# A change to a kernel

A Trainium2 kernel in raw Bass. Each change is traced through the code before it is run; then its result is given, and at the end why.

## The inputs

From the reference program:

~~~python
D_MODEL = 1024
BATCH = 1
SEQ = 2048
DEPTH = 1
POOL_WIDTH = D_MODEL // 2
POOL_WINDOWS = (2, 4, 8, 16)
N_POOL_GROUPS = len(POOL_WINDOWS)
POOL_GROUP = POOL_WIDTH // N_POOL_GROUPS
N_HEADS = 8
HEAD_DIM = 64
ATTN_WIDTH = N_HEADS * HEAD_DIM
Q_BLOCK = 128
IN_WIDTH = 2 * POOL_WIDTH + 4 * ATTN_WIDTH + 2 * D_MODEL
RMS_EPS = 1e-6
kernel_name = "hybrid_pool_stickbreak_gated"
_drawn_inputs = setup_inputs
def setup_inputs(seed: int = 0) -> dict:
    key = jax.random.key(seed)
    ks = jax.random.split(key, 11)
    f32 = jnp.float32
    x = jax.random.normal(ks[0], (BATCH, SEQ, D_MODEL), f32)
    norm_g = 1.0 + 0.05 * jax.random.normal(ks[1], (DEPTH, D_MODEL), f32)
    w_in = jax.random.normal(ks[2], (DEPTH, D_MODEL, IN_WIDTH), f32) * D_MODEL ** -0.5
    b_gate = 0.01 * jax.random.normal(ks[3], (DEPTH, 2 * D_MODEL), f32)
    pool_w = jax.random.normal(ks[4], (DEPTH, N_POOL_GROUPS, POOL_GROUP, POOL_GROUP), f32) * POOL_GROUP ** -0.5
    pool_scale = 1.0 + 0.1 * jax.random.normal(ks[5], (DEPTH, POOL_WIDTH), f32)
    w_pool_up = jax.random.normal(ks[6], (DEPTH, POOL_WIDTH, D_MODEL), f32) * POOL_WIDTH ** -0.5
    w_attn_up = jax.random.normal(ks[7], (DEPTH, ATTN_WIDTH, D_MODEL), f32) * ATTN_WIDTH ** -0.5
    w_out = jax.random.normal(ks[8], (DEPTH, D_MODEL, D_MODEL), f32) * D_MODEL ** -0.5
    final_g = 1.0 + 0.05 * jax.random.normal(ks[9], (D_MODEL,), f32)
    return {"x": x, "norm_g": norm_g, "w_in": w_in, "b_gate": b_gate, "pool_w": pool_w,
            "pool_scale": pool_scale, "w_pool_up": w_pool_up, "w_attn_up": w_attn_up,
            "w_out": w_out, "final_g": final_g}
def setup_inputs(seed=0):
    import zlib
    import numpy as np
    out = dict(_drawn_inputs(seed))
    spreads = {}
    factors = {'b_gate': 45.241}
    for name, (base, spread) in spreads.items():
        noise = np.random.default_rng([zlib.crc32(name.encode()), seed]).standard_normal(out[name].shape)
        drawn = base * np.exp(spread * noise) if base else spread * noise
        out[name] = __import__('jax').numpy.asarray(drawn.astype(out[name].dtype))
    for name, factor in factors.items():
        out[name] = (out[name] * factor).astype(out[name].dtype)
    return out
~~~

## The kernel

This version passes the check below. Parts that the changes do not touch are left out, as marked.

~~~python
from contextlib import ExitStack
import concourse.bass as bass
from concourse import mybir
F32 = mybir.dt.float32
F32R = mybir.dt.float32r
ALU = mybir.AluOpType
ACT = mybir.ActivationFunctionType
P = 128
SEQ = 2048
D = 1024
KT = D // P
TT = SEQ // P
CH = 512
NC = SEQ // CH
HD = 64
HEADS = 8
PAIRS = HEADS // 2
AW = HEADS * HD
# ... lines 19 to 23 left out
DMA = 16
POOL_ORDER = (3, 2, 1, 0)
S_U, S_ZP, S_Q, S_K, S_ZA, S_G = 0, 4, 8, 12, 20, 24
class Arena:
    def __init__(self, nc, at, end):
        self.nc, self.at, self.end = nc, at, end
# ... lines 30 to 41 left out
def strip_product(pe, out, w_hi, w_lo, hT_hi, hT_lo, tok):
    for k in range(KT):
        last = split3(pe, out, w_hi[:, k, :], w_lo[:, k, :], hT_hi[:, k, tok], hT_lo[:, k, tok], k == 0, k == KT - 1)
    return last
def weight_pieces():
    arrival = [0, 2, 1, 3]
    for m in range(KT):
# ... lines 49 to 54 stand in the diff
        self.up, self.w_out, self.y, self.za_d = (w_pool_up, w_attn_up), w_out, (yp_d, at_d), za_d
        self.y_lo = [at("y_lo0", 0, [P, AW // P, CH], F32R), at("y_lo1", 3, [P, AW // P, CH], F32R)]
        self.z_raw = at("z_raw", 1, [P, 2, CH], F32)
        self.row = at("row", 2, [P, 2, D], F32)
        self.raw = self.row[:, :, :].rearrange("p a (b n) -> p (a b) n", n=CH)
        self.raw_in = [sem(f"s4_raw_in{i}") for i in range(self.SLOTS)]
        self.y_in = [sem(f"s4_y_in{b}") for b in range(2)]
        self.z_in = [sem(f"s4_z_in{i}") for i in range(2)]
        self.arrival = weight_pieces()
# ... lines 64 to 78 left out
def build(nc, x, norm_gT, w_strips, w_v, b_gateT, pool_w, pool_scaleT, w_pool_up, w_attn_up, w_out,
# ... lines 80 to 82 left out
    qk_d = scratch("qk_scratch", [2 * PAIRS, P, SEQ])
    v_d = scratch("v_scratch", [SEQ, AW])
    mix_d = scratch("mix_scratch", [PAIRS, P, SEQ])
    yp_d = scratch("y_pool_scratch", [PAIRS, P, SEQ])
    za_d = scratch("z_attn_scratch", [PAIRS, P, SEQ])
    at_d = scratch("attn_scratch", [PAIRS, P, SEQ])
    gate_d = scratch("gate_scratch", [4 * PAIRS, P, SEQ])
    with ExitStack() as ctx:
        def sem(name):
            return ctx.enter_context(nc.semaphore(name))
# ... lines 93 to 96 left out
        ident = fixed("ident", [P, P])
# ... lines 98 to 103 left out
        staging = fixed("staging", [P, 2, CH])
# ... lines 105 to 108 left out
        w_parts = fixed("w_parts", [P, 2, 2, KT, P], F32R)
        w_hi, w_lo = w_parts[:, :, 0, :, :], w_parts[:, :, 1, :, :]
        free_at = fixed.at
        stored1, stored2, stored3, y_stored = ([sem(f"{n}{i}") for i in range(2)] for n in (
            "s1_v_stored", "s2_stored", "s3_res_stored", "s3_y_stored"))
# ... lines 114 to 128 stand in the diff
           w_lo, x, norm_gT, w_v, b_gateT, pool_scaleT, first_strip, v_d, v_out, v_stored):
    wv_hi = sb("wv_hi", [P, KT, AW], F32R)
    wv_lo = sb("wv_lo", [P, KT, AW], F32R)
    xt = sb("xt", [P, 2, D])
    xn = sb("xn", [P, 2, D])
    scaled = sb("scaled", [P, 2, CH])
    stat = sb("stat", [P, TT, 8])
# ... lines 136 to 139 left out
    const_in, ident_done = sem("s1_const_in"), sem("s1_ident_done")
# ... lines 141 to 147 left out
    hi_done, lo_done = sem("s1_hi"), sem("s1_lo")
    v_done, v_copied = sem("s1_v_done"), sem("s1_v_copied")
    with nc.Block() as block:
# ... lines 151 to 178 left out
        def _(pool):
# ... lines 180 to 187 left out
            for t in range(TT):
                for hb in range(2):
# ... lines 190 to 192 left out
                    pool.tensor_tensor(hT_lo[:, k, t * P:(t + 1) * P],
                                       scaled[:, hb, :].rearrange("p (k n) -> p k n", k=4),
                                       hT_hi[:, k, t * P:(t + 1) * P].bitcast(F32),
                                       ALU.subtract).then_inc(lo_done, 1)
# ... lines 197 to 201 left out
        def _(act):
            def part_hi(t):
                for hb in range(2):
                    n = 2 * t + hb
                    act.wait_ge(scaled_done, n + 1)
# ... lines 207 to 212 stand in the diff
                    act.wait_ge(transposed, 2 * (t - 1))
                act.activation(xn[:, t % 2, :], xt[:, t % 2, :], ACT.Square,
                               accum_out=stat[:, t, 0:1]).then_inc(squared, 1)
# ... lines 216 to 218 left out
                act.activation(stat[:, t, 3:4], stat[:, t, 2:3], ACT.Sqrt).then_inc(rooted, 1)
# ... lines 220 to 285 left out
        def _(pe):
            def transpose_tile(t):
                pe.wait_ge(normed, t + 1)
                for hb in range(2):
                    if t >= 2:
                        pe.wait_ge(scaled_done, 2 * (t - 2) + hb + 1)
                    for k in range(4):
                        last = pe.transpose(psum[:, 2 * (t % 2) + hb, k * P:(k + 1) * P],
# ... lines 294 to 306 stand in the diff
            pe.wait_ge(ident_done, 2)
# ... lines 308 to 314 stand in the diff
                    transpose_tile(t + 2)
                project_v(t)
            pe.wait_ge(strip_lo, 1)
# ... lines 318 to 324 stand in the diff
    sums = [sb(f"sums{i}", [P, W]) for i in range(2)]
    pooled = sb("pooled", [P, SEQ])
    pl_hi = sb("pl_hi", [P, SEQ], F32R)
    pl_lo = sb("pl_lo", [P, SEQ], F32R)
    pw = sb("pw", [P, G, P])
# ... lines 330 to 333 left out
    UM, QM = G, 2 * PAIRS
    raw_in, hi_done, lo_done = sem("s2_w_in"), sem("s2_w_hi"), sem("s2_w_lo")
# ... lines 336 to 339 left out
    zeroed, level, pool_hi, pool_lo = sem("s2_zeroed"), sem("s2_level"), sem("s2_pool_hi"), sem("s2_pool_lo")
    levels = {g: WINDOWS[g].bit_length() - 1 for g in range(G)}
    first_level = {}
    at = 0
# ... lines 344 to 348 left out
    def use_of_strip(j, c):
        return 4 * (G - 1) + c if isinstance(j, int) and j == 0 else j * 4 + 4 * G + c
    with nc.Block() as block:
        @block.sync
        def _(sp):
# ... lines 354 to 377 left out
            for c in range(NC):
                put(qk_d[1, :, c * CH:(c + 1) * CH], use_of_strip(1, c), c % 2)
            with sp.Fori(1, QM // 2 - 1) as p:
                for r in range(2):
                    load(p * 2 + (S_Q + 2 + r), p * 2 + (UM + 2 + r))
                    for c in range(NC):
# ... lines 384 to 389 stand in the diff
            act.wait_ge(raw_in, n * DMA + DMA)
# ... lines 391 to 394 left out
        def _(act):
            def take_staging(use, slot):
                if not isinstance(use, int) or use >= 2:
                    act.wait_ge(stored[slot], (use - slot) * (DMA // 2))
                else:
                    act.wait_ge(stored_before[slot], DMA * TT // 2)
            def copy_u(j):
                for c in range(NC):
                    act.wait_ge(proj_done, 4 * j + c + 1)
                    if j >= 2 and c == 0:
                        act.wait_ge(level, first_level[order[j - 2]] + levels[order[j - 2]] + 2)
# ... lines 406 to 445 left out
        def _(pool):
            def weights_lo(n, slot):
                pool.wait_ge(hi_done, n + 1)
                pool.tensor_tensor(w_lo[:, slot, :, :], w_raw[:, :, :], w_hi[:, slot, :, :].bitcast(F32),
                                   ALU.subtract).then_inc(lo_done, 1)
# ... lines 451 to 497 left out
        def _(pe):
# ... lines 499 to 524 left out
            def free_strip(j):
                def wait(c):
# ... lines 527 to 532 left out
                    else:
                        pe.wait_ge(staged, use_of_strip(j, c - 2) + 1)
# ... lines 535 to 547 left out
            pe.wait_ge(lo_done, UM + QM + 1)
            pe.wait_ge(staged, use_of_strip(QM - 1, 2) + 1)
            strip_product(pe, psum[:, 0, :], w_hi[:, 0, :, :], w_lo[:, 0, :, :], hT_hi, hT_lo, slice(0, CH))
def attention_items():
# ... lines 552 to 558 stand in the diff
    LOAD = 4
    STRIPS = 6
    GROUPS = STRIPS * NC
    MM = 3 * KT
    ROWS = 2 * TT
    AHEAD = 2
    ROW_OF = {}
    for n, it in enumerate(ITEMS):
        if it[5]:
            ROW_OF[n] = len(ROW_OF)
    row_at = [sum(1 for m in ROW_OF if m < n) for n in range(NI)]
# ... lines 570 to 575 stand in the diff
        return max(n for n, it in enumerate(ITEMS) if test(it))
    kv_units = [(e, c, last_item(lambda it: it[0] == 1 - e and it[2] == c) - (NI if e == 0 else 0))
                for e in range(2) for c in reversed(range(NC))]
    k_step = [before + 1 for _e, _c, before in kv_units]
    v_step = [before + AV_LAG + 1 for _e, _c, before in kv_units]
    QN = 4
    q_units = [(e, r) for e in range(2) for r in reversed(range(TT // 2))]
    def q_last(u):
# ... lines 584 to 597 stand in the diff
    keep = sb("keep", [P, 2, CH + 1])
    beta = sb("beta", [P, 4, CH])
    left = sb("left", [P, 2, CH + 1])
    wt = sb("wt", [P, 2, 4, 2, P], F32R)
    half_sum = sb("half_sum", [P, 2 * P])
    row_sum = sb("row_sum", [P, 2 * P])
    mix_t = sb("mix_t", [P, CH])
# ... lines 605 to 613 stand in the diff
    keep_done, beta_done = sem("s3_keep"), sem("s3_beta")
    scanned, weights = sem("s3_scanned"), sem("s3_weights")
# ... lines 616 to 621 left out
    def event(pair, per, n):
        p, o = pair
        return p * per + (o * per + n + 1)
# ... lines 625 to 634 left out
    def placed(p, s, prev, own, nxt):
        def here(step):
            if s < 0:
                return (p, 0) if step == s else None
            for there, offset in ((own, 0), (prev, -1), (nxt, 1)):
                if there and step == s - offset * NI:
# ... lines 641 to 646 stand in the diff
        return psum[:, 4 + n % 2, :]
    def bank_o(row):
        return psum[:, 6 + row % 2, 0:2 * P]
    before_in_all = 4 * (len(WINDOWS) + 2 * PAIRS) // 2 * DMA
    with nc.Block() as block:
        @block.sync
        def _(sp):
            def hold(s, value):
                if not isinstance(value, int) or value > 0:
                    sp.wait_ge(s, value)
                    sp.sem_inc(sp_tick, 1)
# ... lines 658 to 680 stand in the diff
                strip = p + (o + (S_ZP, S_ZA)[j]) if j < 2 else p * 4 + (o * 4 + S_G + j - 2)
                sp.dma_start(w_raw[:, :, :], w_strips[strip]).then_inc(w_in, DMA)
            def load_mix(pair, c):
                hold(yp_done, event(pair, NC, c - 1))
                sp.dma_start(mix_t[:, :], mix_d[pair[0] + pair[1], :, c * CH:(c + 1) * CH]).then_inc(mix_in, DMA)
            def store_result(pair, k):
                p, o = pair
                j, c = divmod(k, NC)
                cols = slice(c * CH, (c + 1) * CH)
# ... lines 690 to 698 left out
                sp.dma_start(dst, res[:, k % 2, :]).then_inc(res_stored[k % 2], DMA)
# ... lines 700 to 705 left out
            def open_stage4(s):
                pair, tok = (PAIRS - 1, 0), slice(SEQ - CH, SEQ)
                if s == fin[5 * NC - 1] + 2:
                    sp.wait_ge(proj_done, event(pair, GROUPS, 5 * NC - 1))
                    sp.wait_ge(w_lo_done, event(pair, STRIPS, STRIPS - 1))
                    for i in range(2):
                        sp.wait_ge(res_stored[i], event(pair, GROUPS // 2, NC - 1) * DMA)
# ... lines 713 to 719 left out
                if s == q_step[NQ - 1] + 1:
                    past_first_chunk = last_item(lambda it: it[2] > 0)
                    sp.wait_ge(scored, event(pair, NI, past_first_chunk))
                    sp.wait_ge(q_lo, event(pair, NQ, NQ - 1))
                    sp.wait_ge(y_stored[0], event(pair, 4, 2) * DMA)
                    opening.load_y(sp, 1, tok)
            def walk(p, steps, prev, own, nxt):
                for s in steps:
                    here = placed(p, s, prev, own, nxt)
                    if own and not prev and s == 0:
                        for i in range(2):
                            sp.wait_ge(stored_before[i], before_in_all)
# ... lines 732 to 743 stand in the diff
                            if not (s < 0 and j == 0):
                                load_w(pair, j)
                    for c in range(NC):
# ... lines 747 to 753 stand in the diff
                            if pair := here(n + AV_LAG + 2):
                                store_y(pair, n)
# ... lines 756 to 758 left out
        def _(pe):
            def projections(p, have):
                for j in range(STRIPS):
                    pe.wait_ge(w_lo_done, event((p, 0), STRIPS, j))
                    for c in range(NC):
                        k = j * NC + c
                        if k < have:
                            continue
                        if 2 <= k < 2 * NC + 2:
                            pe.wait_ge(silu_done, event((p, 0), 2 * NC, k - 2))
                        else:
                            wait(pe, act_out, event((p, 0), GROUPS, k - 2))
                        tok = slice(c * CH, (c + 1) * CH)
                        for kt in range(KT):
                            hi, lo = w_hi[:, j % 2, kt, :], w_lo[:, j % 2, kt, :]
                            o = psum[:, k % 2, :]
                            pe.matmul(o, hi, hT_hi[:, kt, tok], start=kt == 0, stop=False)
                            yield
                            pe.matmul(o, hi, hT_lo[:, kt, tok], start=False, stop=False)
                            yield
                            last = pe.matmul(o, lo, hT_hi[:, kt, tok], start=False, stop=kt == KT - 1)
                            if kt == KT - 1:
                                last.then_inc(proj_done, 1)
                            yield
            def score(pair, n):
# ... lines 784 to 788 left out
                cols = slice(i % 2 * P, i % 2 * P + P)
# ... lines 790 to 796 left out
            def turn(pair, n):
                w = ITEMS[n][3]
                pe.wait_ge(weights, event(pair, NI, n))
                wait(pe, wt_lo_done, event(pair, NI, n - 2))
# ... lines 801 to 804 left out
            def weigh(pair, n):
                e, i, c, w, first, final = ITEMS[n]
                row = row_at[n]
                pe.wait_ge(wt_lo_done, event(pair, NI, n))
# ... lines 809 to 813 left out
                                     wt[:, n % 2, j, :, :].rearrange("p a q -> p (a q)"),
                                     start=first and j == 0, stop=final and j == w // P - 1)
# ... lines 816 to 844 stand in the diff
            def split_k(pair, u):
                _e, c, before = kv_units[u]
                act.wait_ge(k_in[u % 2], event(pair, NK // 2, u // 2) * (2 * DMA))
                wait(act, scored, event(pair, NI, before))
                act.activation(km[:, c * CH:(c + 1) * CH], k_raw[:, u % 2, :], ACT.Copy).then_inc(k_hi, 1)
            def split_v(pair, u):
                _e, c, before = kv_units[u]
                act.wait_ge(v_in[u % 2], event(pair, NK // 2, u // 2) * DMA)
                wait(act, weighed, event(pair, NI, before))
                act.activation(vm[:, 4 * c:4 * c + 4, 0:HD], v_raw[:, u % 2, :, :], ACT.Copy).then_inc(v_hi, 1)
            def split_q(pair, u):
                act.wait_ge(q_in[u % 2], event(pair, NQ // 2, u // 2) * (2 * DMA))
                wait(act, scored, event(pair, NI, q_before[u]))
                act.activation(qm_hi[:, u % QN, :], q_raw[:, u % 2, :], ACT.Copy).then_inc(q_hi, 1)
            def split_w(pair, j):
                act.wait_ge(w_in, event(pair, STRIPS, j) * DMA)
                wait(act, proj_done, event(pair, GROUPS, NC * (j - 2) + NC - 1))
# ... lines 862 to 883 left out
            def result(pair, k):
                act.wait_ge(proj_done, event(pair, GROUPS, k))
                if k < 2 and isinstance(pair[0], int) and sum(pair) == 0:
                    act.wait_ge(stored_before[k % 2], before_in_all)
                wait(act, res_stored[k % 2], event(pair, GROUPS // 2, k // 2 - 1), DMA)
                if k < 2 * NC:
                    act.activation(res[:, k % 2, :], psum[:, k % 2, :], ACT.Sigmoid).then_inc(act_out, 1)
# ... lines 891 to 895 left out
            def fetch_bias(pair):
                wait(act, act_out, event(pair, GROUPS, -1))
# ... lines 898 to 900 left out
            def walk(p, steps, prev, own, nxt):
                for s in steps:
                    here = placed(p, s, prev, own, nxt)
                    for u in range(NK):
                        if pair := here(k_step[u]):
                            split_k(pair, u)
                        if pair := here(v_step[u]):
                            split_v(pair, u)
                    for u in range(NQ):
                        if pair := here(q_step[u]):
                            split_q(pair, u)
                    for j in range(STRIPS):
                        if pair := here(w_step[j]):
                            if not (s < 0 and j == 0):
                                split_w(pair, j)
                    if pair := here(BIAS_STEP):
                        fetch_bias(pair)
                    for n in range(NI):
                        if pair := here(n):
                            sigmoids(pair, n)
                    for n in range(NI):
                        if pair := here(n + T_LAG):
                            high_part(pair, n)
                    for n in ROW_OF:
# ... lines 925 to 933 stand in the diff
        def _(dve):
            def scan(pair, n):
# ... lines 936 to 939 left out
                else:
                    dve.wait_ge(scanned, event(pair, NI, n - 1))
                    a = CH - ITEMS[n - 1][3]
                    carry = left[:, (n - 1) % 2, a:a + 1]
                dve.wait_ge(keep_done, event(pair, NI, n))
                k = keep[:, n % 2, span][:, ::-1]
                dve.tensor_tensor_scan(left[:, n % 2, span][:, ::-1], k, k, carry,
                                       ALU.mult, ALU.bypass).then_inc(scanned, 1)
            def weight(pair, n):
                w = ITEMS[n][3]
                dve.wait_ge(beta_done, event(pair, NI, n))
                dve.wait_ge(scanned, event(pair, NI, n))
# ... lines 952 to 970 left out
            def walk(p, steps, prev, own, nxt):
                for s in steps:
                    here = placed(p, s, prev, own, nxt)
# ... lines 974 to 991 left out
        def _(pool):
# ... lines 993 to 1016 left out
            def finish_row(pair, n):
# ... lines 1018 to 1021 left out
                if i % 4 == 3:
                    wait(pool, y_stored[u % 2], event(pair, 4, u // 2 - 1), DMA)
# ... lines 1024 to 1029 left out
            def walk(p, steps, prev, own, nxt):
                before.clear()
                for s in steps:
                    here = placed(p, s, prev, own, nxt)
                    for u in range(NK):
                        if pair := here(k_step[u]):
                            low_k(pair, u)
                        if pair := here(v_step[u]):
                            low_v(pair, u)
                    for u in range(NQ):
                        if pair := here(q_step[u]):
                            low_q(pair, u)
                    for n in ROW_OF:
                        if pair := here(n + AV_LAG + 1):
                            finish_row(pair, n)
                    for c in range(NC):
                        if pair := here(fin[c] + 1):
# ... lines 1047 to 1058 left out
def stage4(nc, sem, psum, sb, sb_y, sb_end, x, gate_d, final_g, out, res_stored, y_stored, opening):
# ... lines 1060 to 1067 left out
    m_hi = sb_end("m_hi", [P, KT, CH], F32R)
    m_lo = sb_end("m_lo", [P, KT, CH], F32R)
    fg = sb_end("fg", [P, D])
    st = sb_end("st4", [P, 2, 8])
    UP, SLOTS, EARLY = 2 * KT, opening.SLOTS, opening.EARLY
# ... lines 1073 to 1079 stand in the diff
    z_done = sem("s4_z_done")
# ... lines 1081 to 1089 left out
    squared, mean, rooted, newton, scaled = (sem(f"s4_{n}") for n in ("squared", "mean", "rooted", "newton", "scaled"))
    finished = sem("s4_finished")
    stored = [sem(f"s4_stored{i}") for i in range(2)]
    NM, NT = KT, CH // P
    def event(c, per, n):
        assert n >= -per
        return c * per + (per + n + 1)
    def tokens(c, t=0, n=CH):
        return bass.ds(c * -CH + ((NC - 1) * CH + t * P), n)
    def piece(i):
        n, slot = arrival[i], raw[:, i % SLOTS, :]
        if n < UP:
            m, b = divmod(n, 2)
            cols = slice(m * P, (m + 1) * P)
            return up_hi[b][:, :, cols], up_lo[b][:, :, cols], slot.rearrange("p (k n) -> p k n", n=P)
        k, h = divmod(n - UP, 2)
        half = slice(h * CH, (h + 1) * CH)
        return wo_hi[:, k, half], wo_lo[:, k, half], slot
    with nc.Block() as block:
        @block.sync
        def _(sp):
            def load_weights(a, b):
                for i in range(a, b):
                    if i >= SLOTS:
                        sp.wait_ge(raw_lo, i - SLOTS + 1)
                    opening.load_piece(sp, i)
# ... lines 1116 to 1121 left out
            def load_gates(c, m):
                sp.wait_ge(m_lo_done, event(c, NM, m - 2))
                for b in range(2):
                    sp.dma_start(gate[:, m % 2 * 2 + b, :], gate_d[b * KT + m, :, tokens(c)]).then_inc(g_in[m % 2], DMA)
# ... lines 1126 to 1128 left out
            def store(c, t):
# ... lines 1130 to 1155 left out
            for i in range(2):
                sp.wait_ge(res_stored[i], PAIRS * 6 * NC // 2 * DMA)
                sp.wait_ge(y_stored[i], PAIRS * 4 * DMA)
            load_gates(0, 0)
            load_z(0, 2)
            load_weights(4, 5)
# ... lines 1162 to 1173 stand in the diff
                for m in range(2, NM):
                    load_gates(c, m)
                finish(c, True)
            for m in range(2, NM):
                load_gates(NC - 1, m)
# ... lines 1179 to 1182 left out
        def _(pe):
            for s, n in ((up_done[0], NM), (up_done[1], NM), (out_done, 2 * NT)):
                pe.sem_inc(s, n)
            def up(c, m, b):
                pe.wait_ge(raw_lo, arrival.index(2 * m + b) + 1)
                pe.wait_ge(gated, event(c, 2 * NM, 2 * m + b - 4))
                for k in range(UK):
                    if m == 0 and k * YN[b] % UK == 0:
                        pe.wait_ge(y_lo_done[b], event(c, YN[b], k * YN[b] // UK))
                    cols = slice(m * P, (m + 1) * P)
# ... lines 1193 to 1195 left out
            def project(c, t, h, ks):
                n = 2 * t + h
                cols, tok = slice(h * CH, (h + 1) * CH), slice(t * P, (t + 1) * P)
# ... lines 1199 to 1218 left out
        def _(act):
            for s, n in ((y_hi_done[0], YN[0]), (y_hi_done[1], YN[1]), (m_hi_done, NM), (squared, NT), (rooted, NT)):
                act.sem_inc(s, n)
            def split_weights(a, b):
                for i in range(a, b):
                    act.wait_ge(raw_in[i % SLOTS], DMA * (i // SLOTS + 1))
                    hi, _lo, slot = piece(i)
                    act.activation(hi, slot, ACT.Copy).then_inc(raw_hi, 1)
# ... lines 1227 to 1239 left out
            def square(c, t):
                act.wait_ge(added, event(c, 2 * NT, 2 * t + 1))
# ... lines 1242 to 1244 left out
            def root(c, t):
                act.wait_ge(mean, event(c, 2 * NT, 2 * t + 1))
                act.activation(st[:, t % 2, 3:4], st[:, t % 2, 2:3], ACT.Sqrt).then_inc(rooted, 1)
# ... lines 1248 to 1255 left out
            split_weights(0, 1)
            split_y0(0)
            split_weights(1, 3)
# ... lines 1259 to 1270 stand in the diff
                    merge(c, m)
                finish(c, True)
            for m in range(NM):
# ... lines 1274 to 1276 left out
        def _(dve):
# ... lines 1278 to 1280 left out
            def weights_lo(a, b):
                for i in range(a, b):
                    dve.wait_ge(raw_hi, i + 1)
                    hi, lo, slot = piece(i)
                    dve.tensor_tensor(lo, slot, hi.bitcast(F32), ALU.subtract).then_inc(raw_lo, 1)
# ... lines 1286 to 1296 left out
            def apply_gates(c, m):
                for b in range(2):
                    g = gate[:, m % 2 * 2 + b, :]
                    dve.wait_ge(g_in[m % 2], c * (NM * DMA) + (NM + m // 2 * 2 + 2) * DMA)
                    dve.wait_ge(up_done[b], event(c, NM, m))
                    dve.tensor_tensor(g, psum[:, m % 2 * 2 + b, :], g, ALU.mult).then_inc(gated, 1)
            def finish_rows(c, t):
                s = st[:, t % 2, :]
                for h in range(2):
                    r = row[:, t % 2, h * CH:(h + 1) * CH]
                    n = 2 * t + h
                    dve.wait_ge(out_done, event(c, 2 * NT, n))
# ... lines 1309 to 1311 left out
                dve.wait_ge(squared, event(c, NT, t))
                dve.tensor_scalar(s[:, 1:2], s[:, 0:1], 1.0 / D, EPS, ALU.mult, ALU.add).then_inc(mean, 1)
                dve.wait_ge(mean, event(c, 2 * NT, 2 * t))
                dve.reciprocal(s[:, 2:3], s[:, 1:2]).then_inc(mean, 1)
                dve.wait_ge(rooted, event(c, NT, t))
                dve.tensor_scalar(s[:, 4:5], s[:, 3:4], s[:, 3:4], s[:, 1:2], ALU.mult,
                                  ALU.mult).then_inc(newton, 1)
# ... lines 1319 to 1328 stand in the diff
                        y0_low(c + 1)
                    if following and 1 <= t <= 2:
                        y1_low(c + 1, 2 * t - 2, 2 * t - 1)
                    finish_rows(c, t)
            weights_lo(0, 1)
            y0_low(0)
            weights_lo(1, 3)
# ... lines 1336 to 1348 stand in the diff
                    apply_gates(c, m)
                finish(c, True)
            for m in range(NM):
# ... lines 1352 to 1354 left out
        def _(pool):
            for s, n in ((z_done, UK), (summed, NM), (m_lo_done, NM)):
                pool.sem_inc(s, n)
            def gate_attention(c, k):
# ... lines 1359 to 1361 left out
                pool.tensor_tensor(z, y_lo[1][:, k, :].bitcast(F32), z, ALU.mult).then_inc(z_done, 1)
            def merge(c, m):
                g = m % 2 * 2
                pool.wait_ge(gated, event(c, 2 * NM, 2 * m + 1))
                pool.tensor_tensor(gate[:, g, :], gate[:, g, :], gate[:, g + 1, :], ALU.add).then_inc(summed, 1)
                pool.wait_ge(m_hi_done, event(c, NM, m))
# ... lines 1368 to 1408 left out
~~~

## The check

Each version is built for the chip and then run in the instruction-level simulator with its race detector on. The run must end, and the outputs must be finite and agree with the reference within bounds. A version can fail by a data race, a semaphore race, a deadlock, NaN or inf, wrong values, a read of memory that it has not written, or a refusal by the build. The simulator fills memory that was never written with NaN and refuses most reads of bytes that still belong to an earlier tile.

## Change 1, to the kernel above

~~~diff
--- before.py
+++ after.py
@@ -49,6 +49,35 @@
         arrival += [2 * m + 4, 2 * m + 5] if m + 2 < KT else []
         arrival += [2 * KT + 2 * m, 2 * KT + 2 * m + 1]
     return arrival
+class HeadLoads:
+    def __init__(self, nc, sem, free_at, qk_d, v_d):
+        at = nc.alloc_sbuf_tensor_at
+        self.k_raw = at("k_raw", [P, 2, CH], F32, offset=free_at)
+        self.v_raw = at("v_raw", [P, 2, 4, HD], F32, offset=free_at + 4096)
+        self.q_raw = at("q_raw", [P, 2, 2 * P], F32, offset=free_at + 14336)
+        self.k_in, self.v_in, self.q_in = ([sem(f"s3_{n}_in{i}") for i in range(2)] for n in "kvq")
+        self.qk_d, self.v_d = qk_d, v_d
+    def load_k(self, sp, pair, u, e, c):
+        for h in range(2):
+            sp.dma_start(self.k_raw[h * HD:(h + 1) * HD, u % 2, :],
+                         self.qk_d[pair[0] + (pair[1] + PAIRS), e * HD:(e + 1) * HD, c * CH:(c + 1) * CH]
+                         ).then_inc(self.k_in[u % 2], DMA)
+    def load_v(self, sp, pair, u, e, c):
+        cols = bass.ds(pair[0] * P + (pair[1] * P + e * HD), HD)
+        sp.dma_start(self.v_raw[:, u % 2, :, :],
+                     self.v_d[c * CH:(c + 1) * CH, cols].rearrange("(a q) d -> q a d", q=P)
+                     ).then_inc(self.v_in[u % 2], DMA)
+    def load_q(self, sp, pair, u, e, r):
+        for h in range(2):
+            sp.dma_start(self.q_raw[h * HD:(h + 1) * HD, u % 2, :],
+                         self.qk_d[pair[0] + pair[1], e * HD:(e + 1) * HD, r * 2 * P:(r + 1) * 2 * P]
+                         ).then_inc(self.q_in[u % 2], DMA)
+    def load_first(self, sp):
+        for u in range(2):
+            self.load_k(sp, (0, 0), u, 0, NC - 1 - u)
+            if u == 0:
+                self.load_q(sp, (0, 0), 0, 0, TT // 2 - 1)
+            self.load_v(sp, (0, 0), u, 0, NC - 1 - u)
 class Opening:
     SLOTS, EARLY = 4, 3
     def __init__(self, sem, at, w_pool_up, w_attn_up, w_out, yp_d, at_d, za_d):
@@ -114,15 +143,17 @@
         stage1(nc, sem, psum, Arena(nc, free_at, end), ident, ident_r, mask_f, mask_r, gcol, bcol, pscol,
                hT_hi, hT_lo, w_raw, w_hi, w_lo, x, norm_gT, w_v, b_gateT, pool_scaleT,
                w_strips[S_U + POOL_ORDER[0]], v_d, staging, stored1)
+        head_loads = HeadLoads(nc, sem, free_at, qk_d, v_d)
         stage2(nc, sem, psum, Arena(nc, free_at, end), pscol, hT_hi, hT_lo, w_raw, w_hi, w_lo,
-               w_strips, pool_w, pool_fix, qk_d, mix_d, staging, stored1, stored2)
+               w_strips, pool_w, pool_fix, qk_d, mix_d, staging, stored1, stored2,
+               head_loads)
         w_at = free_at - 5 * KT * P * 4
         places = [w_at, w_at + 8192, free_at, free_at + 8192]
         opening = Opening(sem, lambda name, i, shape, dtype: nc.alloc_sbuf_tensor_at(
             name, shape, dtype, offset=places[i]), w_pool_up, w_attn_up, w_out, yp_d, at_d, za_d)
         stage3(nc, sem, psum, Arena(nc, free_at, end), ident, ident_r, mask_r, bcol, hT_hi, hT_lo,
                w_raw, w_hi, w_lo, w_strips, qk_d, v_d, mix_d, yp_d, za_d, at_d, gate_d, staging,
-               stored2, stored3, y_stored, opening)
+               stored2, stored3, y_stored, opening, head_loads)
         stage4(nc, sem, psum, Arena(nc, hT_at, w_at), Arena(nc, free_at - 8192, free_at),
                Arena(nc, free_at + 2 * 8192, end), x, gate_d, final_g, out, stored3, y_stored, opening)
 def stage1(nc, sem, psum, sb, ident, ident_r, mask_f, mask_r, gcol, bcol, pscol, hT_hi, hT_lo, w_raw, w_hi,
@@ -207,6 +238,8 @@
                     act.activation(hT_hi[:, 4 * hb:4 * hb + 4, t * P:(t + 1) * P],
                                    scaled[:, hb, :].rearrange("p (k n) -> p k n", k=4),
                                    ACT.Copy).then_inc(hi_done, 1)
+            act.wait_ge(ident_done, 2)
+            act.activation(stat[:, 0, 7:8], ident[:, 0:1], ACT.Sqrt)
             for t in range(TT):
                 act.wait_ge(x_in[t % 2], DMA * (t // 2 + 1))
                 if t >= 2:
@@ -294,13 +327,17 @@
                                             xn[:, t % 2, (4 * hb + k) * P:(4 * hb + k + 1) * P], ident[:, :])
                     last.then_inc(transposed, 1)
             def project_v(t):
-                pe.wait_ge(lo_done, 2 * t + 2)
+                pe.wait_ge(lo_done, 2 * t + (2 if t else 1))
                 if t >= 2:
                     pe.wait_ge(v_copied, t - 1)
                 tok = slice(t * P, (t + 1) * P)
                 for k in range(KT):
                     if t == 0 and k % 2 == 0:
                         pe.wait_ge(wv_lo_done, k // 2 + 1)
+                    if t == 0 and k == KT // 2:
+                        pe.wait_ge(lo_done, 2)
+                    if t == 0 and k == KT - 2:
+                        transpose_tile(1)
                     last = split3(pe, psum[:, 4 + t % 2, :], hT_hi[:, k, tok], hT_lo[:, k, tok],
                                   wv_hi[:, k, :], wv_lo[:, k, :], k == 0, k == KT - 1)
                 last.then_inc(v_done, 1)
@@ -308,7 +345,6 @@
             pe.wait_ge(consts_r, 2)
             transpose_tile(0)
             project_v(0)
-            transpose_tile(1)
             transpose_tile(2)
             for t in range(1, TT):
                 if t + 2 < TT:
@@ -318,7 +354,7 @@
             pe.wait_ge(scaled_done, 2 * (TT - 2) + 1)
             strip_product(pe, psum[:, 0, :], w_hi[:, 0, :, :], w_lo[:, 0, :, :], hT_hi, hT_lo, slice(0, CH))
 def stage2(nc, sem, psum, sb, pscol, hT_hi, hT_lo, w_raw, w_hi, w_lo, w_strips, pool_w, pool_fix,
-           qk_d, mix_d, store, stored_before, stored):
+           qk_d, mix_d, store, stored_before, stored, head_loads):
     G = len(WINDOWS)
     W = PAD + SEQ
     us = [sb(f"u{i}", [P, W]) for i in range(2)]
@@ -384,6 +420,12 @@
                         put(qk_d[p * 2 + r, :, c * CH:(c + 1) * CH], use_of_strip(p * 2 + r, c), c % 2)
             load(S_ZP, UM + QM)
             for j in (QM - 2, QM - 1):
+                if j == QM - 1:
+                    sp.wait_ge(level, at)
+                    for i in range(2):
+                        sp.wait_ge(stored[i], use_of_strip(PAIRS + 1, 0) // 2 * DMA)
+                        sp.wait_ge(stored_before[i], DMA * TT // 2)
+                    head_loads.load_first(sp)
                 for c in range(NC):
                     put(qk_d[j, :, c * CH:(c + 1) * CH], use_of_strip(j, c), c % 2)
         def scalar_weights(act, n, slot):
@@ -552,7 +594,8 @@
     return [(e, i, c, (i % 4 + 1) * P if c == i // 4 else CH, c == i // 4, c == 0)
             for e in range(2) for i in reversed(range(TT)) for c in reversed(range(i // 4 + 1))]
 def stage3(nc, sem, psum, sb, ident, ident_r, mask_r, bcol, hT_hi, hT_lo, w_raw, w_hi, w_lo, w_strips,
-           qk_d, v_d, mix_d, yp_d, za_d, at_d, gate_d, res, stored_before, res_stored, y_stored, opening):
+           qk_d, v_d, mix_d, yp_d, za_d, at_d, gate_d, res, stored_before, res_stored, y_stored, opening,
+           head_loads):
     ITEMS = attention_items()
     NI = len(ITEMS)
     T_LAG, AV_LAG = 2, 3
@@ -570,6 +613,9 @@
     cost = [450.0 + 3.1 * it[3] for it in ITEMS]
     due = [round(sum(cost[:s + 1]) / sum(cost) * GROUPS * MM) for s in range(NI)]
     fin = [next(s for s in range(NI) if due[s] >= (k + 1) * MM) for k in range(GROUPS)]
+    LATE, KEPT = fin[GROUPS - NC - 1], (GROUPS - NC) * MM
+    due_last = [due[s] if s <= LATE else KEPT + round((due[s] - KEPT) * (NC - 1) / NC) for s in range(NI)]
+    fin_last = [next(s for s in range(NI) if due_last[s] >= (k + 1) * MM) for k in range(GROUPS - 1)] + [NI + AV_LAG - 1]
     def first_item(test):
         return next(n for n, it in enumerate(ITEMS) if test(it))
     def last_item(test):
@@ -584,14 +630,14 @@
         e, r = q_units[u % len(q_units)]
         return last_item(lambda it: it[0] == e and it[1] // 2 == r) - (0 if u >= 0 else NI)
     q_before = [q_last(u - QN) for u in range(len(q_units))]
-    q_step = [max(q_before[u] + 1, first_item(lambda it: it[0] == e and it[1] // 2 == r) - 4)
+    q_step = [max(q_before[u] + 1, first_item(lambda it: it[0] == e and it[1] // 2 == r) - (4 if u else 8))
               for u, (e, r) in enumerate(q_units)]
     w_step = [fin[(NC * (j - 2) + NC - 1) % GROUPS] + 1 - (NI if j < 2 else 0) for j in range(STRIPS)]
     BIAS_STEP = 6
-    k_raw = sb("k_raw", [P, 2, CH])
-    v_raw = sb("v_raw", [P, 2, 4, HD])
+    k_raw, v_raw, q_raw = head_loads.k_raw, head_loads.v_raw, head_loads.q_raw
+    sb.at += 6144
     km = sb("km", [P, SEQ], F32R)
-    q_raw = sb("q_raw", [P, 2, 2 * P])
+    sb.at += 2048
     vm = sb("vm", [P, TT, 2 * HD], F32R)
     qm_hi = sb("qm_hi", [P, QN, 2 * P], F32R)
     qm_lo = sb("qm_lo", [P, QN, 2 * P], F32R)
@@ -605,9 +651,7 @@
     bias = sb("bias", [P, 4])
     y_out = sb("y_out", [P, 2, CH])
     w_in, w_hi_done, w_lo_done = sem("s3_w_in"), sem("s3_w_hi"), sem("s3_w_lo")
-    k_in = [sem(f"s3_k_in{i}") for i in range(2)]
-    v_in = [sem(f"s3_v_in{i}") for i in range(2)]
-    q_in = [sem(f"s3_q_in{i}") for i in range(2)]
+    k_in, v_in, q_in = head_loads.k_in, head_loads.v_in, head_loads.q_in
     k_hi, v_hi, q_hi = sem("s3_k_hi"), sem("s3_v_hi"), sem("s3_q_hi")
     k_lo, v_lo, q_lo = sem("s3_k_lo"), sem("s3_v_lo"), sem("s3_q_lo")
     scored, turned, weighed = sem("s3_scored"), sem("s3_turned"), sem("s3_weighed")
@@ -641,6 +685,12 @@
                     return (p, offset)
             return None
         return here
+    def formed(p, s, prev, own, nxt, k, lag):
+        if own and s == (fin if nxt else fin_last)[k] + lag:
+            return (p, 0)
+        if prev and s + NI == (fin if own else fin_last)[k] + lag:
+            return (p, -1)
+        return None
     def bank_s(n):
         return psum[:, 2 + n % 2, :]
     def bank_t(n):
@@ -658,23 +708,15 @@
             def load_k(pair, u):
                 e, c, _before = kv_units[u]
                 hold(k_lo, event(pair, NK, u - 2))
-                for h in range(2):
-                    sp.dma_start(k_raw[h * HD:(h + 1) * HD, u % 2, :],
-                                 qk_d[pair[0] + (pair[1] + PAIRS), e * HD:(e + 1) * HD, c * CH:(c + 1) * CH]
-                                 ).then_inc(k_in[u % 2], DMA)
+                head_loads.load_k(sp, pair, u, e, c)
             def load_v(pair, u):
                 e, c, _before = kv_units[u]
                 hold(v_lo, event(pair, NK, u - 2))
-                cols = bass.ds(pair[0] * P + (pair[1] * P + e * HD), HD)
-                sp.dma_start(v_raw[:, u % 2, :, :], v_d[c * CH:(c + 1) * CH, cols].rearrange("(a q) d -> q a d", q=P)
-                             ).then_inc(v_in[u % 2], DMA)
+                head_loads.load_v(sp, pair, u, e, c)
             def load_q(pair, u):
                 e, r = q_units[u]
                 hold(q_lo, event(pair, NQ, u - 2))
-                for h in range(2):
-                    sp.dma_start(q_raw[h * HD:(h + 1) * HD, u % 2, :],
-                                 qk_d[pair[0] + pair[1], e * HD:(e + 1) * HD, r * 2 * P:(r + 1) * 2 * P]
-                                 ).then_inc(q_in[u % 2], DMA)
+                head_loads.load_q(sp, pair, u, e, r)
             def load_w(pair, j):
                 hold(w_lo_done, event(pair, STRIPS, j - 1))
                 p, o = pair
@@ -732,12 +774,12 @@
                     if own and not nxt:
                         open_stage4(s)
                     for u in range(NK):
-                        if pair := here(k_step[u] - LOAD):
+                        if (pair := here(k_step[u] - LOAD)) and not (s < 0 and u < 2):
                             load_k(pair, u)
-                        if pair := here(v_step[u] - LOAD):
+                        if (pair := here(v_step[u] - LOAD)) and not (s < 0 and u < 2):
                             load_v(pair, u)
                     for u in range(NQ):
-                        if pair := here(q_step[u] - LOAD):
+                        if (pair := here(q_step[u] - LOAD)) and not (s < 0 and u < 1):
                             load_q(pair, u)
                     for j in range(STRIPS):
                         if pair := here(w_step[j] - LOAD):
@@ -747,7 +789,7 @@
                         if pair := here(fin[c] + 1 - LOAD):
                             load_mix(pair, c)
                     for k in range(GROUPS):
-                        if pair := here(fin[k] + 2):
+                        if pair := formed(p, s, prev, own, nxt, k, 2):
                             store_result(pair, k)
                     for n in ROW_OF:
                         if ITEMS[n][1] % 4 == 0:
@@ -816,29 +858,36 @@
                 last.then_inc(weighed, 1)
             def walk(p, steps, prev, own, nxt):
                 have = 1 if own and not prev else 0
-                proj, done = projections(p, have), have * MM
+                if own:
+                    proj = running[0] = projections(p, have)
+                    plan = due if nxt else due_last
+                else:
+                    proj, plan = running[0], [round((s + 1) / AV_LAG * MM) for s in range(AV_LAG)]
+                done = have * MM
                 if have:
                     pe.sem_inc(proj_done, 1)
                     for done in range(MM + 1, AHEAD * MM + 1):
                         next(proj)
                 for s in steps:
                     here = placed(p, s, prev, own, nxt)
-                    half = (due[s - 1] if s > 0 else 0) + due[s] if own else 0
+                    forming = own or (prev and s < AV_LAG)
+                    half = (plan[s - 1] if s > 0 else 0) + plan[s] if forming else 0
                     for n in range(NI):
                         if pair := here(n):
                             score(pair, n)
-                    while own and 2 * done < half:
+                    while forming and 2 * done < half:
                         next(proj)
                         done += 1
                     for n in range(NI):
                         if pair := here(n + T_LAG):
                             turn(pair, n)
-                    while own and done < due[s]:
+                    while forming and done < plan[s]:
                         next(proj)
                         done += 1
                     for n in range(NI):
                         if pair := here(n + AV_LAG):
                             weigh(pair, n)
+            running = [None]
             turns(pe, walk)
         @block.scalar
         def _(act):
@@ -925,9 +974,10 @@
                         if pair := here(n + AV_LAG + 1):
                             other_half(pair, n)
                     for k in range(GROUPS):
-                        if pair := here(fin[k] + 1):
+                        if pair := formed(p, s, prev, own, nxt, k, 1):
                             result(pair, k)
             bias_tick = sem("s3_bias_tick")
+            act.activation(half_sum[:, 0:1], ident[:, 0:1], ACT.Sigmoid)
             act.sem_inc(w_hi_done, 1)
             turns(act, walk)
         @block.vector
@@ -1073,7 +1123,7 @@
     arrival = opening.arrival
     n_raw = len(arrival)
     up_ready = [arrival.index(2 * m + 1) + 1 for m in range(KT)]
-    by = [up_ready[min(m + 1, KT - 1)] for m in range(KT - 1)] + [n_raw]
+    by = [up_ready[min(m + 2, KT - 1)] for m in range(KT - 2)] + [n_raw - 2, n_raw]
     fg_in = sem("s4_fg_in")
     raw_in, y_in, z_in = opening.raw_in, opening.y_in, opening.z_in
     raw_hi, raw_lo = sem("s4_raw_hi"), sem("s4_raw_lo")
@@ -1162,12 +1212,12 @@
             load_z(0, 3)
             load_weights(5, 6)
             load_gates(0, 1)
-            load_weights(6, by[1])
+            load_weights(6, by[0])
             sp.dma_start(fg[:, :], final_g.partition_broadcast(P)).then_inc(fg_in, DMA)
-            for m in range(2, NM):
+            for m in range(1, NM):
                 load_weights(by[m - 1], by[m])
-                load_gates(0, m)
-            load_weights(by[NM - 1], n_raw)
+                if m >= 2:
+                    load_gates(0, m)
             sp.wait_ge(raw_lo, n_raw)
             finish(0, True)
             with sp.Fori(1, NC - 1) as c:
@@ -1259,12 +1309,11 @@
             split_y1(0, 0, 1)
             split_weights(3, 4)
             split_y1(0, 2, 3)
-            split_weights(4, by[1])
+            split_weights(4, by[0])
             for m in range(NM):
-                if m >= 2:
+                if m >= 1:
                     split_weights(by[m - 1], by[m])
                 merge(0, m)
-            split_weights(by[NM - 1], n_raw)
             finish(0, True)
             with act.Fori(1, NC - 1) as c:
                 for m in range(NM):
@@ -1319,10 +1368,10 @@
                 dve.wait_ge(newton, event(c, 2 * NT, 2 * t))
                 dve.tensor_scalar(s[:, 5:6], s[:, 4:5], -0.5, 1.5, ALU.mult, ALU.add).then_inc(newton, 1)
                 dve.wait_ge(newton, event(c, 2 * NT, 2 * t + 1))
+                dve.tensor_tensor(s[:, 6:7], s[:, 3:4], s[:, 5:6], ALU.mult).then_inc(scaled, 1)
+                dve.wait_ge(scaled, event(c, NT, t))
                 r = row[:, t % 2, :]
-                dve.tensor_scalar(r, r, s[:, 3:4], s[:, 5:6], ALU.mult, ALU.mult).then_inc(scaled, 1)
-                dve.wait_ge(scaled, event(c, NT, t))
-                dve.tensor_tensor(r, r, fg[:, :], ALU.mult).then_inc(finished, 1)
+                dve.scalar_tensor_tensor(r, r, s[:, 6:7], fg[:, :], ALU.mult, ALU.mult).then_inc(finished, 1)
             def finish(c, following):
                 for t in range(NT):
                     if following and t == 0:
@@ -1336,13 +1385,12 @@
             y1_low(0, 0, 1)
             weights_lo(3, 4)
             y1_low(0, 2, 3)
-            weights_lo(4, by[1])
+            weights_lo(4, by[0])
             for m in range(NM):
-                if m >= 2:
+                if m >= 1:
                     weights_lo(by[m - 1], by[m])
                 apply_gates(0, m)
             dve.wait_ge(fg_in, DMA)
-            weights_lo(by[NM - 1], n_raw)
             finish(0, True)
             with dve.Fori(1, NC - 1) as c:
                 for m in range(NM):
~~~

### Trace

**1. The diff, in order.**
- `HeadLoads`: k_raw at free_at, v_raw at +4096, q_raw at +14336, six load semaphores, load helpers, `load_first`.
- build: the object goes to stage2 and stage3.
- stage1 act: wait on `ident_done`, then a Sqrt into stat[:, 0, 7:8]. stage1 pe: `project_v(0)` starts on lo_done 1, waits for 2 at k == 4, and transposes tile 1 at k == 6.
- stage2 sync: waits on level, stored and stored_before, then `load_first`.
- stage3: `due_last`, `fin_last` and `formed`; the lead of q_step[0] goes from 4 to 8; arena skips of 6144 and 2048; first loads skipped at s < 0; the projection generator carries into the tail; a Sigmoid into half_sum.
- stage4: `by` shifted, loads, splits and low parts rearranged, final scaling fused with fg.

**2. Head buffer places.** k_raw holds 2·512·4 = 4096 bytes and v_raw 2·4·64·4 = 2048, which ends at 6144. km takes 8192, to 14336. q_raw takes 2048, to 16384. The skips `sb.at += 6144` and `sb.at += 2048` match exactly, so no stage 3 tensor overlaps them.

**3. Stage 1.** Does `project_v(0)` read a missing low half? Each hb increments lo_done once; k 0..3 use hb 0, and `if t == 0 and k == KT // 2: pe.wait_ge(lo_done, 2)` covers k 4..7. Tile 1 transposes into banks 2 and 3, while the open group is in bank 4. Clearing written-bits in banks 2 and 3 leaves bank 4 alone, as the Trainium skill's PSUM page states (a zero region is one bank). The act Sqrt reads ident after its wait, and no printed line reads column 7.

**4. `load_first` in stage 2.** Are the DRAM rows stored by then? K comes from qk_d[4], whose strip uses are 32..35; Q comes from qk_d[0], uses 12..15. The wait is `use_of_strip(PAIRS + 1, 0) // 2 * DMA` = 36 // 2 · 16 = 288 per slot, which is 18 stores per slot, uses 0..35. `take_staging` waits for the preceding store in a slot before refilling it, so a later store cannot supply the 288 early. v_d needs 8 · 16 = 128 per slot, equal to `DMA * TT // 2`. The u buffers underneath are guarded by `level` reaching `at`; the loop that forms `at` is left out.

**5. Skipped loads of the first pair.** NI = 2·4·(1+2+3+4) = 80. In e = 1, items 40..55 are i 15..12, 56..67 are i 11..8, 68..75 are i 7..4, and 76..79 are i 3..0.
k_step for u = 0, 1, 2, 3: last items 52, 65, 74, 79 less 80, plus 1, give −27, −14, −5, 0. The skip removes u 0 and 1 of K and V, exactly those in `load_first`. K u = 2 then waits for k_lo 1, which u = 0 supplies. This part is consistent.

**6. q_step[0] by hand.** `q_before[0]` = q_last(−4), which is unit 12 (e = 1, r = 3, i = 7 and 6). Its last item is 71, less 80 = −9. So q_step[0] = max(−8, 0 − 8) = −8. With the old lead it was max(−8, −4) = −4. LOAD is 4, so the load moves from −8 to −12, which in a pair's own steps is 80 − 12 = 68.

**7. Which unit of the current pair owns that time?** u = 14 is e = 1, r = 1, i = 3 and 2, whose first item is 76. q_last(10) is unit 10, r = 5, last item 61. q_step[14] = max(62, 72) = 72, so its load is at 68. Unit 13 has first item 72, giving step 68 and load 64. Unit 15 has first item 78, giving step 74 and load 70. The loads of the next pair's u = 0 and this pair's u = 14 both fall in step 68, and both use q_raw slot 0.

**8. Does the code order within the step make this safe?** The sync walk runs `for u in range(NQ)`, so u = 0 comes before u = 14. At s = 68 with a next pair, `placed` tests `(nxt, 1)`: step == 68 − 80 = −12, so `here(-12)` returns (p, 1). The guard `not (s < 0 and u < 1)` does not apply since s = 68. `load_q` first executes `hold(q_lo, event(pair, NQ, u - 2))`. With NQ = 16 (eight r values for each of two e), event((p, 1), 16, −2) = 16p + 16 − 2 + 1 = 16p + 15.

**9. Can q_lo reach 16p + 15?** For p = 0 that is 15, the low parts of u 0..14. Only u 0..13 have been loaded: 14 increments. The load of u = 14 is later in the same sync stream, behind this wait. Its low part by `low_q` needs the loaded data. `hold` skips only nonpositive integer values, so 15 is a real wait. If q_lo had a preset increment, the printed event counts would all be one too easy; none is printed.

**10. Does another engine break the cycle?** Scalar also runs u = 0 before u = 14 at s = 72. `split_q` for the next pair's u = 0 waits `q_in[0]` for event((0, 1), 8, 0)·32 = 9·32. Slot 0 would have received only u 0, 2, ..., 12, which is 7 loads. Scalar therefore cannot reach u = 14 either. Before the change, the next u = 0 loaded at 76, after 68 and 70, and both orders were sound.

**11. Remaining places.** `formed` gives k = 23 the step 82 + lag, and the tail plan ends at MM on its third step; the step range in `turns` is left out. Stage 4: `by` has 6 + 2 = 8 entries, and loads, splits and low parts all use by[0] then by[m − 1]..by[m] up to n_raw. The fused scale waits for `scaled` before reading s[:, 6:7]. Each operand is in SBUF.

**12. Weighing.** Steps 8 to 10 give a circular wait on every schedule: sync waits for the low part of unit 14, whose load it has yet to issue. It is met near the end of the first pair in stage 3, before any stage 4 work. The forecast is a deadlock.

Verdict before the run: it deadlocks (chance of passing: 3 in 100).

### Result

The version deadlocked.

~~~text
DeadlockException: Deadlock detected!
simulate(): machine quiescent with 6 timeline(s) still parked — deadlock:
  Core 0: ACT waits for SP, SP waits for PL, PL waits for ACT.
  The program has branches, so an instruction said to be still to come may never run.
  Core 0: ACT is stuck at I-10882 (EventSemaphore, just before kernel.py:907): s3_q_in0 (Sem139) is 224 and must be >= 288. SP I-3050 (DMACopy, kernel.py:72) would add 16, but comes 1 instruction after I-3049, where SP is stuck; 33 more instructions would add to it.
  Core 0: SP is stuck at I-3049 (EventSemaphore, just before kernel.py:72): s3_q_lo (Sem171) is 14 and must be >= 15. PL I-15941 (TensorTensor, kernel.py:1047) would add 1, but comes 1 instruction after I-15940, where PL is stuck; 33 more instructions would add to it.
  Core 0: PL is stuck at I-15940 (EventSemaphore, just before kernel.py:1047): s3_q_hi (Sem168) is 14 and must be >= 17. ACT I-10883 (Activation, kernel.py:907) would add 1, but comes 1 instruction after I-10882, where ACT is stuck; 33 more instructions would add to it.
  Core 0: PE is stuck at I-5697 (EventSemaphore, just before kernel.py:855): s3_wt_lo (Sem180) is 70 and must be >= 71. DVE I-13945 (TensorTensor, kernel.py:1007) would add 1, but comes 3 instructions after I-13940, where DVE is stuck; 169 more instructions would add to it.
  Core 0: DVE is stuck at I-13940 (TensorScalarPtr, kernel.py:996): s3_keep (Sem175) is 72 and must be >= 73. ACT I-10889 (Activation, kernel.py:916) would add 1, but comes 5 instructions after I-10882, where ACT is stuck; 167 more instructions would add to it.
~~~

## Trying a fix

Steps 8 to 10 found it: SP's q_lo is 14 against 15, ACT's q_in0 is 224 against 288, PL's q_hi is 14 against 17. The lead of 8 set it off; q_step[0] must follow q_step[15], at 74, for the counts to keep unit order.

~~~diff
--- before.py
+++ after.py
@@ -631,5 +631,5 @@
         return last_item(lambda it: it[0] == e and it[1] // 2 == r) - (0 if u >= 0 else NI)
     q_before = [q_last(u - QN) for u in range(len(q_units))]
-    q_step = [max(q_before[u] + 1, first_item(lambda it: it[0] == e and it[1] // 2 == r) - (4 if u else 8))
+    q_step = [max(q_before[u] + 1, first_item(lambda it: it[0] == e and it[1] // 2 == r) - 4)
               for u, (e, r) in enumerate(q_units)]
     w_step = [fin[(NC * (j - 2) + NC - 1) % GROUPS] + 1 - (NI if j < 2 else 0) for j in range(STRIPS)]
~~~

With a lead of 4, q_step[0] is -4: the next pair's unit 0 loads at step 76, after units 14 and 15 at 68 and 70, and splits at 76, after 72 and 74. The first pair's unit 0 still comes from load_first. No space or count changes. The remaining risk is a fault hidden so far in the tail projections of stage 3 or the regrouped weights of stage 4. Chance of passing: 88 in 100.

The patched version passed the check.

The pass confirms that restoring the lead of 4 cures the circular wait; nothing was switched off (the patched version was not run on a chip). It gives up one part of the change, the earlier split of each pair's first query unit and, for every pair after the first, its earlier load; `load_first` stays. One number in the try is wrong: with q_step[0] at -4 and LOAD at 4, the next pair's unit 0 loads at step 80 - 8 = 72, not 76. Step 72 still follows 68 and 70, so the order holds. By the printed steps a lead of 5 would also keep unit order, with the load at step 71 and the split at 75; that was not run.

## Why change 1 failed

The rule comes from the code: each engine meets its own waits in program order, so a wait that needs a unit issued later on the same stream cannot end. Before the change, the lead of 4 kept the next pair's unit 0 behind units 14 and 15 on sync, scalar and Pool alike. The Trainium skill's hang page names unsatisfiable semaphore waits as a cause of hangs, so a chip would hang too (not run).

The trace in hindsight. The forecast was right. Steps 8 to 10 decided it, after steps 6 and 7 placed both loads at step 68; their counts hold against the message. Step 10 has one false number: before the change the next pair's unit 0 loaded at step 72, and 76 was the step of its split. Its conclusion, that both orders were sound, stands.

Step 9 left open whether `q_lo` carries a preset increment; the printed value settles that it has none to help. Step 4 rests partly on the left-out lines that form `at`, and step 11 on the left-out range in `turns`. The deadlock does not settle either. The patched version passes with those parts unchanged, which supports them only in the simulator.

To carry over. When a lookahead step in a software pipeline that wraps into the next iteration is moved earlier, recompute where it lands among the current iteration's tail units on each in-order engine. Check that none of its waits needs, directly or through another engine, a unit issued later on the same stream.
